# A change to a kernel

A Trainium2 kernel in Tile. Each change is traced through the code before it is run; then its result is given, and at the end why.

## The inputs

From the reference program:

~~~python
D_MODEL = 1024
BATCH = 1
SEQ = 256
DEPTH = 2
D_BRANCH = 512
M_HEADS = 4
M_HEAD_DIM = D_BRANCH // M_HEADS
M_CHUNK = 64
M_CONV = 4
R_BLOCKS = 8
R_BLOCK_DIM = D_BRANCH // R_BLOCKS
R_CONV = 4
R_C = 8.0
A_HEADS = 8
A_HEAD_DIM = D_BRANCH // A_HEADS
IDX_HEADS = 8
IDX_DIM = 64
TOPK_MAX = 256
Q_BLOCK = 128
ROPE_THETA = 10000.0
D_FF = 3 * D_MODEL
FFN_CONV = 3
EPS = 1e-6
IN_SPLITS = (
    2 * D_BRANCH,
    D_BRANCH,
    D_BRANCH,
    M_HEADS,
    M_HEADS,
    D_BRANCH,
    D_BRANCH,
    D_BRANCH,
    D_BRANCH,
    D_BRANCH,
    IDX_HEADS * IDX_DIM,
    IDX_DIM,
    IDX_HEADS,
    3 * D_MODEL,
)
N_IN = sum(IN_SPLITS)
DEPTH_2 = 1
D_MIX = 2 * D_MODEL
D_SSD = D_MIX // 2
D_SC = D_MIX - D_SSD
SSD_HEADDIM = 64
SSD_HEADS = D_SSD // SSD_HEADDIM
SSD_GROUPS = 4
SSD_HPG = SSD_HEADS // SSD_GROUPS
SSD_STATE = 128
SSD_CONV = 4
D_XBC = D_SSD + 2 * SSD_GROUPS * SSD_STATE
CHUNK = 128
SC_GROUPS = 16
SC_CONV = 3
N_META = 16
META_PAD = CHUNK - N_META
def setup_inputs(seed=0):
    out = dict(first_inputs(seed))
    for name, value in second_inputs(seed + 1).items():
        if name != "x":
            out[name + "_2"] = value
    return out
def setup_inputs(seed=0):
    import zlib
    import numpy as np
    out = dict(_drawn_inputs(seed))
    spreads = {}
    factors = {'mlstm_i_bias': 64.0,
     'rglru_b_a': 7.557,
     'rglru_b_x': 3.866,
     'ssd_norm_2': 10.044,
     'sc_norm_2': 11.072,
     'router_group_b_2': 24.818,
     'router_expert_b_2': 39.574,
     'norm_final_2': 8.067,
     'mlstm_conv_b': 2.917,
     'mlstm_norm': 2.784,
     'ssd_conv_b_2': 3.128,
     'norm_ffn_2': 7.451}
    for name, (base, spread) in spreads.items():
        noise = np.random.default_rng([zlib.crc32(name.encode()), seed]).standard_normal(out[name].shape)
        drawn = base * np.exp(spread * noise) if base else spread * noise
        out[name] = __import__('jax').numpy.asarray(drawn.astype(out[name].dtype))
    for name, factor in factors.items():
        out[name] = (out[name] * factor).astype(out[name].dtype)
    return out
~~~

## The kernel

This version passes the check below. Parts that the changes do not touch are left out, as marked.

~~~python
from contextlib import ExitStack
import concourse.bass as bass
import concourse.tile as tile
from concourse import mybir
from concourse._compat import with_exitstack
F32 = mybir.dt.float32
F32R = mybir.dt.float32r
I32 = mybir.dt.int32
BF16 = mybir.dt.bfloat16
AF = mybir.ActivationFunctionType
ALU = mybir.AluOpType
AX = mybir.AxisListType
PSUM = bass.MemoryType.PSUM
T = 256
NM = 16
TT2 = T + NM
D = 1024
KD = 8
EPS = 1e-6
BIG = 1e30
AHEAD = 1000
URGENT = 3000
FIRST = 1000000
ROOT_AT = 1
def dram(ap, offset, dims):
    return bass.AP(tensor=ap.tensor, offset=ap.offset + offset, ap=dims)
@with_exitstack
def tile_two_blocks(ctx: ExitStack, tc: tile.TileContext, I, out, dbg=None):
    nc = tc.nc
    V, S, G, PE = nc.vector, nc.scalar, nc.gpsimd, nc.tensor
    dbg = dbg or {}
    cp = ctx.enter_context(tc.tile_pool(name="cp", bufs=1))
    pp = ctx.enter_context(tc.tile_pool(name="pp", bufs=4, space=PSUM))
    pb = ctx.enter_context(tc.tile_pool(name="pb", bufs=4, space=PSUM))
    sp = ctx.enter_context(tc.tile_pool(name="sp", bufs=2))
    rings = {"raw": [], "whi": [], "wlo": []}
    def open_ring(stack, name, raw, split):
        pool = stack.enter_context(tc.tile_pool(name=name, bufs=1, reuse_waits="tile"))
        for tag, n in (("raw", raw), ("whi", split), ("wlo", split)):
            rings[tag] += [(pool, name + tag, n)] * n
    def ring_tile(tag, cols_, dt):
        pool, name, n = rings[tag].pop(0)
        rings[tag].append((pool, name, n))
        return pool.tile([128, cols_], dt, name=name, bufs=n)
    def close_ring(name):
        for tag in rings:
            rings[tag] = [r for r in rings[tag] if r[1] != name + tag]
    def raw_tile():
        return ring_tile("raw", 2048, F32)
    def split_tiles():
        return ring_tile("whi", 1024, F32R), ring_tile("wlo", 1024, F32R)
    def bank():
        return pp.tile([128, 512], F32, name="mm")
    def cbank():
        return pb.tile([128, 512], F32, name="big")
    def long_sum():
        return [cbank().rearrange("p (m t) -> p m t", m=2) for _ in range(4)]
    def dump(name, ap):
        if name in dbg:
            nc.sync.dma_start(dbg[name], ap)
    X = cp.tile([128, KD, TT2], F32, name="X")
    open_ring(ctx, "ra", 3, 4)
    c0 = ExitStack()
    hp_ = c0.enter_context(tc.tile_pool(name="hp", bufs=1))
    hh = hp_.tile([128, KD, TT2], F32R, name="hh")
    hl = hp_.tile([128, KD, TT2], F32R, name="hl")
    rw = c0.enter_context(tc.tile_pool(name="rw", bufs=4, reuse_waits="tile"))
    def raw4(dt=F32):
        return rw.tile([128, 4 * TT2], dt, name="rw")
    c1 = ExitStack()
    c1p = c1.enter_context(tc.tile_pool(name="c1p", bufs=1))
    ld_stack = ExitStack()
    ld = ld_stack.enter_context(tc.tile_pool(name="ld", bufs=2))
    with tc.tile_pool(name="ini", bufs=1) as ini:
        ji = ini.tile([128, 256], I32, name="ji")
        ident = cp.tile([128, 128], F32, name="ident")
# ... lines 77 to 79 left out
        quarter = cp.tile([128, 128], F32, name="quarter")
        V.memset(quarter, 0.25 / D)
        warm = cp.tile([128, 1], F32, name="warm")
        eps_c = cp.tile([128, 3], F32, name="eps_c")
# ... lines 84 to 86 left out
        rs = cp.tile([128, TT2], F32, name="rs")
        V.memset(rs[:, 0:NM], 1.0)
        ge = ini.tile([128, 256], F32, name="ge")
        V.tensor_scalar(ge, ji, 0.0, None, op0=ALU.is_ge)
        mask_t = c1p.tile([128, 256], F32, name="mask_t")
        V.tensor_scalar(mask_t, ge, 0.5, 2 * BIG, op0=ALU.subtract, op1=ALU.mult)
        vis = []
        for qt in range(2):
            le = ini.tile([128, 256], F32, name=f"le{qt}")
            V.tensor_scalar(le, ji, 128.0 * qt, None, op0=ALU.is_le)
            vq = c1p.tile([128, 128 * (qt + 1)], F32, name=f"vis{qt}")
            V.tensor_scalar(vq, le[:, :128 * (qt + 1)], 1.0, BIG, op0=ALU.subtract, op1=ALU.mult)
            vis.append(vq)
        zero = cp.tile([128, TT2], F32, name="zero")
        V.memset(zero, 0.0)
        kT = c1p.tile([128, 4, T], F32, name="kT")
        kiT = c1p.tile([128, T], F32, name="kiT")
        vext = c1p.tile([128, 2, 4, 130], F32, name="vext")
        V.memset(vext[:, :, :, 128:130], 1.0)
    def mm3(o, wh, wl, xh, xl, start, stop, skip=False):
        PE.matmul(o, lhsT=wh, rhs=xh, start=start, stop=False, skip_group_check=skip)
        PE.matmul(o, lhsT=wh, rhs=xl, start=False, stop=False, skip_group_check=skip)
        PE.matmul(o, lhsT=wl, rhs=xh, start=False, stop=stop, skip_group_check=skip)
    def split(hi, lo, src):
        S.activation(hi, src, AF.Copy)
        V.tensor_tensor(lo, src, hi.bitcast(F32), op=ALU.subtract)
    def wload(src, a, b):
        raw = raw_tile()
        v = raw[:, :a * b].rearrange("p (a b) -> p a b", a=a)
        with tc.high_priority(offset=AHEAD):
            nc.sync.dma_start(v, src)
        return v
    def wsplit(v, a, b):
        hi, lo = split_tiles()
        h = hi[:, :a * b].rearrange("p (a b) -> p a b", a=a)
        l = lo[:, :a * b].rearrange("p (a b) -> p a b", a=a)
        with tc.high_priority(offset=AHEAD):
            split(h, l, v)
        return h, l
    def cols(w, c0, n, r0=0, k=KD):
        return w[r0:r0 + 128 * k, c0:c0 + n].rearrange("(k p) c -> p k c", p=128)
    def normed(k, n0, n1):
        return hh[:, k, n0:n1], hl[:, k, n0:n1]
    def proj(w, c0, consume, n0=NM, n1=TT2, per_k=None, x=normed, bank=bank):
        raw = wload(cols(w, c0, 256), KD, 256)
        wide = n1 - n0 > T
        if wide:
            outs = [bank()[:, :n1 - n0] for _ in range(2)]
        else:
            ps = bank().rearrange("p (m t) -> p m t", m=2)[:, :, :n1 - n0]
            outs = [ps[:, 0], ps[:, 1]]
        ws = {}
        def step(m, k):
            if m not in ws:
                ws[m] = wsplit(raw[:, :, 128 * m:128 * m + 128], KD, 128)
            mm3(outs[m], ws[m][0][:, k], ws[m][1][:, k], *x(k, n0, n1),
                k == 0 and (m == 0 or wide), k == KD - 1, skip=True)
        if per_k:
            for k in range(KD):
                for m in range(2):
                    step(m, k)
                per_k(k)
            for m in range(2 if wide else 0):
                consume(m, outs[m])
        else:
            for m in range(2):
                for k in range(KD):
                    step(m, k)
                if wide:
                    consume(m, outs[m])
        if not wide:
            consume(ps)
    def plain(k):
        pass
    def load_few(parts, n):
        raw = raw_tile()[:, :KD * n].rearrange("p (k c) -> p k c", k=KD)
        c = 0
        for w, c0, m in parts:
            nc.sync.dma_start(raw[:, :, c:c + m], cols(w, c0, m))
            c += m
        hi, lo = (t.rearrange("p (k r c) -> p k r c", k=KD, c=n) for t in split_tiles())
        split(hi, lo, raw[:, :, None, :].to_broadcast([128, KD, 128 // n, n]))
        return (hi.rearrange("p k r c -> p k (r c)"), lo.rearrange("p k r c -> p k (r c)"))
    def proj_few(parts, n, n0, n1, x=normed):
        wh, wl = load_few(parts, n)
        ps = bank()[:, :n1 - n0]
        for k in range(KD):
            mm3(ps, wh[:, k], wl[:, k], *x(k, n0, n1), k == 0, k == KD - 1)
        return ps
    def proj_tok(w, c0, consume):
        ps = [bank(), bank()]
        for c in range(2):
            raw = wload(cols(w, c0, 512, 512 * c, 4), 4, 512)
            for j in range(2):
                wh, wl = wsplit(raw[:, 2 * j:2 * j + 2], 2, 512)
                for tt in range(2):
                    for i in range(2):
                        k = 4 * c + 2 * j + i
                        ts = slice(NM + 128 * tt, NM + 128 * tt + 128)
                        PE.matmul(ps[tt], lhsT=hh[:, k, ts], rhs=wh[:, i], start=k == 0, stop=False)
                        PE.matmul(ps[tt], lhsT=hh[:, k, ts], rhs=wl[:, i], start=False, stop=False)
                        PE.matmul(ps[tt], lhsT=hl[:, k, ts], rhs=wh[:, i], start=False, stop=k == KD - 1)
        for tt in range(2):
            consume(tt, ps[tt])
    def down_step(acc, w2, first, last, rh, rl, done=None):
        raw = wload(w2, 2, 1024)
        ws = [wsplit(raw[:, i:i + 1], 1, 1024) for i in range(2)]
        pairs = [(0, 1), (2, 3), (4, 5), (6, 7)] if last else [range(KD)]
        for p, pair in enumerate(pairs):
            for i in range(2):
                for m in pair:
                    ms = slice(128 * m, 128 * m + 128)
                    mm3(acc[m // 2][:, m % 2], ws[i][0][:, 0, ms], ws[i][1][:, 0, ms], rh[:, i], rl[:, i],
                        first and i == 0 and m % 2 == 0, last and i == 1, skip=True)
            if last:
                if p:
# ... lines 203 to 208 left out
    def flush(keep=0):
        while len(later) > keep:
            f, *a = later.pop(0)
            f(*a)
    def defer(*call):
        flush()
        later.append(call)
    def defer_more(*call):
        later.append(call)
    chains = []
    def tick(n=2):
        for c in chains[:n]:
            if next(c, "end") == "end":
                chains.remove(c)
    def finish(c):
        while c in chains:
            if next(c, "end") == "end":
                chains.remove(c)
    def warm_root(f=AF.Ln):
        tc.keep_in_program_order(S.activation(warm, eps_c[:, 2:3], f))
    def square_sum(ps, lo=NM, hi=TT2, g=None, start=True):
        n = hi - lo
        sums = []
        @urgent
        def step(k):
            if k % 2 == 0:
                sums.append(sp.tile([128, 2, T], F32, name="sq", bufs=2)[:, :, :n])
            if g is not None:
                S.activation(sums[-1][:, k % 2], X[:, k, lo:hi], AF.Square, scale=g[:, k:k + 1])
            elif k % 2:
                S.activation(sums[-1], X[:, k - 1:k + 1, lo:hi], AF.Square)
            if k % 2 and k > 1:
                V.tensor_tensor(sums[0], sums[0], sums.pop(), op=ALU.add)
        def total():
            for i in range(2):
                PE.matmul(ps, lhsT=quarter, rhs=sums[0][:, i], start=start and i == 0, stop=i == 1,
                          skip_group_check=True)
        return step, total
    def at_step(n, f):
        return lambda k: f() if k == n else None
    def inv_root_cols(o, v, add=EPS / 4):
        q, z = (sp.tile([128, 2], F32, name=nm)[:, :v.shape[1]] for nm in ("cq", "cz"))
        S.activation(q, v, AF.Sqrt, bias=eps_c[:, 0:1])
        V.reciprocal(o, q)
        V.scalar_tensor_tensor(z, v, add, o, op0=ALU.add, op1=ALU.mult)
        V.tensor_tensor(z, z, q, op=ALU.add)
        V.reciprocal(o, z)
    def urgent(f):
        def g(*a, **k):
            with tc.high_priority(offset=URGENT):
                return f(*a, **k)
        return g
    def inv_root(o, v, add=EPS / 4, bias=0):
        n = v.shape[1]
        q = sp.tile([128, T], F32, name="rq", bufs=1)[:v.shape[0], :n]
        S.activation(q, v, AF.Ln, bias=eps_c[:v.shape[0], bias:bias + 1])
        S.activation(q, q, AF.Exp, scale=-0.5)
        V.scalar_tensor_tensor(o, v, add, q, op0=ALU.add, op1=ALU.mult)
        V.tensor_tensor(o, o, q, op=ALU.mult)
        V.tensor_scalar(o, o, -0.25, 0.75, op0=ALU.mult, op1=ALU.add)
        V.tensor_tensor(o, o, q, op=ALU.mult)
    def scale_split(g, lo=NM, hi=TT2, ks=range(KD)):
        for k in ks:
            hn = sp.tile([128, T], F32, name="hn", bufs=4)[:, :hi - lo]
            V.scalar_tensor_tensor(hn, X[:, k, lo:hi], g[:, k:k + 1], rs[:, lo:hi], op0=ALU.mult, op1=ALU.mult)
            split(hh[:, k, lo:hi], hl[:, k, lo:hi], hn)
    def scaling(g, k0, n=4):
        def step(k):
            if (k + 1) % (KD // n) == 0:
                scale_split(g, ks=[k0 + k // (KD // n)])
        return step
    class RawSplit:
        def __init__(self, g, before=0):
            self.g, self.lo = g, NM - before
            self.h, self.l = ([raw4(F32R)[:, :4 * (T + before)].rearrange("p (k t) -> p k t", k=4)
                               for _ in range(2)] for _ in range(2))
            if before:
                for q in range(2):
                    for dst, src in ((self.h, hh), (self.l, hl)):
                        S.activation(dst[q][:, :, :before], src[:, 4 * q:4 * q + 4, self.lo:NM].bitcast(F32), AF.Copy)
        def of(self, k, n0=NM, n1=TT2):
            return tuple(r[k // 4][:, k % 4, n0 - self.lo:n1 - self.lo] for r in (self.h, self.l))
        def __call__(self, p):
            with tc.high_priority(offset=URGENT):
                for k in (2 * p, 2 * p + 1):
                    h, l = self.of(k)
                    g = self.g[:, k:k + 1]
                    S.activation(h, X[:, k, NM:], AF.Copy, scale=g)
                    ins = V.scalar_tensor_tensor(l, X[:, k, NM:], g, h.bitcast(F32), op0=ALU.mult, op1=ALU.subtract)
            return ins
    def conv(o, ps, w, b, taps, n):
        if b is None:
            S.activation(o, ps, AF.Copy, scale=w(taps - 1))
        else:
            S.activation(o, ps, AF.Identity, bias=b, scale=w(taps - 1))
        for j in range(1, taps):
            V.scalar_tensor_tensor(o[:, j:n], ps[:, :n - j], w(taps - 1 - j), o[:, j:n],
                                   op0=ALU.mult, op1=ALU.add)
    def log1p_small(o, e, tmp):
        s, s2 = tmp
        V.tensor_scalar(s, e, 2.0, None, op0=ALU.add)
        V.reciprocal(s, s)
        V.tensor_tensor(s, s, e, op=ALU.mult)
        V.tensor_tensor(s2, s, s, op=ALU.mult)
        V.tensor_scalar(o, s2, 1.0 / 17, 1.0 / 15, op0=ALU.mult, op1=ALU.add)
        for d in (13, 11, 9, 7, 5, 3, 1):
            V.tensor_tensor(o, o, s2, op=ALU.mult)
            V.tensor_scalar(o, o, 1.0 / d, None, op0=ALU.add)
        V.scalar_tensor_tensor(o, o, 2.0, s, op0=ALU.mult, op1=ALU.mult)
    def softplus(o, x, tmp):
        e, s, s2 = tmp
        V.tensor_scalar(e, x, -1.0, None, op0=ALU.mult)
        V.tensor_tensor(e, e, x, op=ALU.min)
        S.activation(e, e, AF.Exp)
        log1p_small(o, e, (s, s2))
        V.scalar_tensor_tensor(o, x, 0.0, o, op0=ALU.max, op1=ALU.add)
    def load_params(name, parts, eng=None):
        n = sum(r for r, _ in parts)
        rows = sp.tile([128, 128], F32, name="prow")
# ... lines 328 to 331 left out
        ps = bank()[:, :n]
        PE.transpose(ps, rows[:n], ident[:n, :n])
        pc = cp.tile([128, n], F32, name=name)
        V.tensor_copy(pc, ps)
        res, r0 = [], 0
        for r, _ in parts:
# ... lines 338 to 340 left out
    def vec(ap):
        return ap.rearrange("(m p) -> m p", p=128)
    def mat(ap):
        return ap.rearrange("j (m p) -> (j m) p", p=128)
    with ld_stack:
        xtok = [ld.tile([128, D], F32, name="xtok") for _ in range(2)]
# ... lines 347 to 351 left out
        copies, raws = [], {}
# ... lines 353 to 366 left out
        with first:
            meta = ld.tile([16, D], F32, name="meta")
# ... lines 369 to 373 left out
            pos_i = ld.tile([128, T], I32, name="pos_i")
            with tc.high_priority(offset=FIRST):
                S.dma_start(pos_i, dram(I["positions"], 0, [[0, 128], [1, T]]))
            inv = ld.tile([128, 1], F32, name="inv")
            with tc.high_priority(offset=FIRST):
                S.dma_start(inv, I["inv_freq"])
            ang = ld.tile([128, T], F32, name="ang")
# ... lines 381 to 383 left out
            MAGIC = 12582912.0
            nrd = ld.tile([128, T], F32, name="nrd")
# ... lines 386 to 390 left out
            cos = c1p.tile([128, T], F32, name="cos")
            sin = c1p.tile([128, T], F32, name="sin")
# ... lines 393 to 400 left out
    def params1(l):
        Q = P1[l] = {}
# ... lines 403 to 411 left out
        ifb = Q["ifb"] = cp.tile([128, 8], F32, name=f"ifb{l}")
        G.dma_start(ifb[:, 0:4], dram(I["mlstm_i_bias"][l], 0, [[0, 128], [1, 4]]))
        G.dma_start(ifb[:, 4:8], dram(I["mlstm_f_bias"][l], 0, [[0, 128], [1, 4]]))
        for t_, nm in (("wa", "rglru_w_a"), ("wx", "rglru_w_x")):
            w_ = Q[t_] = b1.tile([128, 4, 128], F32, name=t_)
# ... lines 417 to 420 left out
        sm = b1.tile([128, 3, 4], F32, name="sm")
        splus = b1.tile([128, 4], F32, name="splus")
        nlam = b1.tile([128, 4], F32, name="nlam")
        V.tensor_scalar(nlam, Q["lam"], -1.0, None, op0=ALU.mult)
        softplus(splus, nlam, (sm[:, 0], sm[:, 1], sm[:, 2]))
        for nm, f in (("sc_n", -4.0), ("sc_p", 4.0)):
            Q[nm] = b1.tile([128, 4], F32, name=nm)
            V.tensor_scalar(Q[nm], splus, f, None, op0=ALU.mult)
    def block1(l):
        W = I["w_in"][l]
        g_mix = P1[l]["g_mix"] if l else g0
        cs_r = b1.tile([128, 2, T], F32, name="f2", bufs=6)
        def rope_into(dst, ps, c, s):
            n = ps.shape[1]
            sw = b1.tile([128, 2, T], F32, name="f2", bufs=6)[:, :n]
            for b in range(4):
                a = 32 * (b ^ 1)
                S.activation(sw[32 * b:32 * b + 32], ps[a:a + 32], AF.Copy)
            t1 = b1.tile([128, 2, T], F32, name="f2", bufs=6)[:, :n]
            V.tensor_tensor(t1, ps, c[:, None, :].to_broadcast([128, n, T]), op=ALU.mult)
            V.tensor_tensor(sw, sw, s[:, None, :].to_broadcast([128, n, T]), op=ALU.mult)
            V.tensor_tensor(dst, t1, sw, op=ALU.add)
# ... lines 443 to 449 left out
        def q_root():
            total()
            urgent(inv_root)(rs[:, NM:], st)
            V.tensor_tensor(cs_r[:, 0], cos, rs[:, NM:], op=ALU.mult)
            V.tensor_tensor(cs_r[:, 1], sin, rs[:, NM:], op=ALU.mult)
        def rope_raw(dst):
            return lambda ps: rope_into(dst, ps, cs_r[:, 0], cs_r[:, 1])
        def q1_done(ps):
            rope_raw(qi[:, 0:2])(held[0])
            rope_raw(qi[:, 2:4])(ps)
# ... lines 460 to 464 left out
        proj(W, 4872, q1_done, per_k=at_step(ROOT_AT, q_root), x=raw)
        ps = proj_few([(W, 5128, 64)], 64, NM, TT2, raw)
        rope_raw(kiT[:, None, :])(ps[:, None, :])
        ps = proj_few([(W, 5192, 8), (W, 2048, 8)], 16, NM, TT2, raw)
        msb = b1.tile([16, T], F32, name="f1", bufs=4)
# ... lines 470 to 473 left out
        Q = P1[l]
# ... lines 475 to 478 left out
        def index_chain():
            for qt in range(2):
                n = 128 * (qt + 1)
                acc = b1.tile([128, n], F32, name=f"acc{qt}")
                for hp in (0, 2):
                    for j in range(2):
# ... lines 485 to 489 left out
                        rl = b1.tile([128, 2, T], F32, name="f2", bufs=6)[:, :, :n]
# ... lines 491 to 498 left out
                m8 = b1.tile([128, 8], F32, name="m8", bufs=2)
# ... lines 500 to 504 left out
                bq = b1.tile([128, n], F32, name=f"bias{qt}")
# ... lines 506 to 510 left out
        def attention_chain():
            for qt, h0, nh in ((0, 0, 8), (1, 0, 4), (1, 4, 4)):
# ... lines 513 to 529 left out
                nm = b1.tile([128, 8], F32, name="nm", bufs=2)[:, :nh]
                V.tensor_reduce(nm, s, axis=AX.X, op=ALU.max, negate=True)
                den = b1.tile([128, 8], F32, name="den", bufs=2)[:, :nh]
# ... lines 533 to 541 left out
                for q in range(2):
# ... lines 543 to 545 left out
                    pt = b1.tile([128, 512], F32, name="f2", bufs=6)
# ... lines 547 to 561 left out
        def gate_chain():
            g3 = b1.tile([128, 3, 2, 4], F32, name="g3")
# ... lines 564 to 573 left out
            lfi = b1.tile([4, 2, T], F32, name="f2", bufs=6)
# ... lines 575 to 589 left out
        def rglru_chain():
            for m in range(4):
# ... lines 592 to 595 left out
                tr = b1.tile([128, 2, T], F32, name="f2", bufs=6)
# ... lines 597 to 600 left out
                a2 = b1.tile([128, T], F32, name="f1", bufs=4)
# ... lines 602 to 613 left out
        def mlstm_chain():
            c_s = 0.25 * 128 ** -0.5
            mst = b1.tile([128, 2, 4, 4], F32, name="mst")
            num = f4([128, 2, 4, 128])
            for hp in range(2):
                Ps = []
                for j in range(2):
# ... lines 621 to 623 left out
                    e = b1.tile([128, 384], F32, name="f15", bufs=4)
# ... lines 625 to 635 left out
                for tt in range(2):
# ... lines 637 to 648 left out
                    for j in range(2):
                        h = 2 * hp + j
                        sqm = b1.tile([128, 128], F32, name="sqm", bufs=2)
# ... lines 652 to 671 left out
            for hp in range(2):
# ... lines 673 to 676 left out
                ya = b1.tile([128, 2, T], F32, name="f2", bufs=6)
# ... lines 678 to 681 left out
        w8 = b1.tile([128, 2, 8], F32, name="w8")
        gi = b1.tile([128, 2, 4], F32, name="gi")
        gf = b1.tile([128, 2, 4], F32, name="gf")
        lf = b1.tile([128, 2, 4], F32, name="lf")
        rows = b1.tile([4, 3, T], F32, name="rows")
        bm = b1.tile([128, 2, 8], F32, name="bm")
        em = b1.tile([128, 2, 4], F32, name="em")
        def few_chain():
            ps = cbank()
            for tt in range(2):
                PE.transpose(ps[:, 16 * tt:16 * tt + 16], msb[:, 128 * tt:128 * tt + 128], ident[:16, :16])
            mt = ps[:, :32].rearrange("p (a b) -> p a b", a=2)
            V.tensor_scalar(w8, mt[:, :, 0:8], 8.0 ** -0.5, None, op0=ALU.mult)
            V.tensor_tensor(gi, mt[:, :, 8:12], ifb[:, None, 0:4].to_broadcast([128, 2, 4]), op=ALU.add)
            V.tensor_tensor(gf, mt[:, :, 12:16], ifb[:, None, 4:8].to_broadcast([128, 2, 4]), op=ALU.add)
            yield
            chains.append(gate_chain())
            yield from index_chain()
# ... lines 700 to 713 left out
        yBh, yBl = (fp.tile([128, 4, T], F32R, name=nm, bufs=2) for nm in ("yh", "yl"))
        yCh, yCl = (fp.tile([128, 4, T], F32R, name=nm, bufs=2) for nm in ("yh", "yl"))
        def rx_done(c, ps):
            for j in range(2):
                m = 2 * c + j
                conv(xr[:, m], ps[:, j], lambda tap: rcw[:, 4 * tap + m:4 * tap + m + 1], rcb[:, m:m + 1], 4, T)
# ... lines 720 to 729 left out
        def mqk_done(c, ps):
            for j in range(2):
                m = 2 * c + j
                y = b1.tile([128, T], F32, name="f1", bufs=4)
                conv(y, ps[:, j], lambda tap: mcw[:, 8 * tap + m:8 * tap + m + 1], mcb[:, m:m + 1], 4, T)
                th = b1.tile([128, T], F32, name="f1", bufs=4)
                S.activation(th, y, AF.Tanh, scale=0.5)
                dst = (mq if m < 4 else mk)[:, m % 4]
                V.scalar_tensor_tensor(dst, th, 1.0, y, op0=ALU.add, op1=ALU.mult)
# ... lines 739 to 745 left out
        def mo_done(c, ps):
            o = og[:, 2 * c:2 * c + 2]
            S.activation(o, ps, AF.Tanh, scale=0.5)
            for j in range(2):
                V.tensor_scalar(o[:, j], o[:, j], 1.0, mnm[:, 2 * c + j:2 * c + j + 1], op0=ALU.add, op1=ALU.mult)
# ... lines 751 to 758 left out
        for n, i in enumerate((1, 2, 0)):
# ... lines 760 to 764 left out
            if n == 1:
                yAh, yAl = (fp.tile([128, 4, T], F32R, name=nm, bufs=2) for nm in ("yh", "yl"))
            yh, yl = ((yAh, yAl), (yBh, yBl), (yCh, yCl))[i]
            for mp in range(4):
                mg = mgs[mp // 2][:, 2 * (mp % 2):2 * (mp % 2) + 2]
                th = b1.tile([128, 2, T], F32, name="f2", bufs=6)
# ... lines 771 to 785 left out
                if n == 2:
                    mh = b1.tile([128, 2, T], F32R, name="mh", bufs=2)
                    ml = b1.tile([128, 2, T], F32R, name="ml", bufs=2)
# ... lines 789 to 801 left out
        step, total = square_sum(st)
        def u_root():
            total()
            urgent(inv_root)(rs[:, NM:], st)
        def with_root(ps):
            h = b1.tile([128, 2, T], F32, name="f2", bufs=6)
            V.tensor_tensor(h, ps, rs[:, None, NM:].to_broadcast([128, 2, T]), op=ALU.mult)
            return h
        def g_done(f, pr, ps):
            for j in range(2):
                m = 2 * f + j
                conv(pr[:, j], ps[:, j], lambda tap: fcw[:, 24 * tap + m:24 * tap + m + 1], fcb[:, m:m + 1], 3, T)
            S.activation(pr, pr, AF.Gelu_apprx_tanh)
        def u_done(f, pr, ps):
            if f != 1:
                flush()
            V.tensor_tensor(pr, pr, ps, op=ALU.mult)
            mh = b1.tile([128, 2, T], F32R, name="mh", bufs=2)
            ml = b1.tile([128, 2, T], F32R, name="ml", bufs=2)
            split(mh, ml, pr)
            if f == 11:
                raws["mix"] = RawSplit(*((P1[1]["g_mix"],) if l == 0 else (g12, 2)))
            (defer if f != 1 else defer_more)(down_step, acc, cols(I["ffn_down"][l], 0, D, 256 * f, 2), f == 0, f == 11, mh, ml, raws["mix"])
        raw = raws["ffn"].of
        proj(Wu, 0, held.append, per_k=step, x=raw)
        proj(Wu, 3072, held.append, per_k=at_step(ROOT_AT, u_root), x=raw)
        for f in range(1, 12):
            pr = b1.tile([128, 2, T], F32, name="f2", bufs=6)
            def g1_done(ps):
                pr0 = b1.tile([128, 2, T], F32, name="f2", bufs=6)
                g_done(0, pr0, with_root(held[0]))
                u_done(0, pr0, with_root(held[1]))
                g_done(1, pr, with_root(ps))
            if f == 1:
                proj(Wu, 256, g1_done, per_k=scaling(g_ffn, 0), x=raw)
            else:
                proj(Wu, 256 * f, lambda ps: g_done(f, pr, ps))
                if f == 2:
                    flush(1)
            if f == 1:
                proj(Wu, 3072 + 256, lambda ps: u_done(f, pr, with_root(ps)), per_k=scaling(g_ffn, 4), x=raw)
            else:
                proj(Wu, 3072 + 256 * f, lambda ps: u_done(f, pr, ps))
            if l == 0 and f == 5:
                params1(1)
            if l == 1 and f == 5:
                late_params()
        flush()
        dump(f"x{l}", X)
    P2 = {}
    def late_params():
        j3 = b1.tile([128, 128], I32, name="f1", bufs=4)
# ... lines 854 to 856 left out
        j4 = b1.tile([128, 128], I32, name="f1", bufs=4)
# ... lines 858 to 864 left out
        P2["b"] = load_params("p2b", [(8, vec(I["norm_final"])), (8, vec(I["norm_ffn_2"][0]))])
        for i, nm in enumerate(("dt_bias_2", "A_log_2")):
            G.dma_start(prow2[:, i], dram(I[nm][0], 0, [[0, 128], [1, 16]]))
        for b in range(2):
# ... lines 869 to 875 left out
        V.tensor_tensor(g_f1e, g_f1, g_f1, op=ALU.mult)
        V.tensor_scalar(g_f1e, g_f1e, EPS, None, op0=ALU.add)
        ge = sp.tile([128, 2, 8], F32, name="ge")
# ... lines 879 to 882 left out
        V.tensor_scalar(g_f1e, g_f1e, 0.5, None, op0=ALU.mult)
        V.tensor_tensor(g12, P2["a"][0], P2["b"][0], op=ALU.mult)
        warm_root()
        ps = bank()[:, :NM]
        step, total = square_sum(ps, 0, NM)
        for k in range(KD):
            step(k)
        total()
        inv_root(rs[:, :NM], ps)
        scale_split(P2["a"][0], 0, NM)
        V.memset(rs[:, :NM], 1.0)
    prow2 = cp.tile([128, 2, 16], F32, name="prow2")
    Dcol = cp.tile([128, 8], F32, name="Dcol")
    g12 = cp.tile([128, 8], F32, name="g12")
    g_f1e = cp.tile([128, 8], F32, name="g_f1e")
    rbias = cp.tile([128, 20], F32, name="rbias")
    wr = cp.tile([128, KD, 20], F32, name="wr")
    before = cp.tile([128, 2, 128], BF16, name="before")
    slot = cp.tile([128, 128], F32, name="slot")
    down4 = cp.tile([128, 4], F32, name="down4")
    with c1:
        b1 = c1.enter_context(tc.tile_pool(name="b1", bufs=1, reuse_waits="tile"))
        fp = c1.enter_context(tc.tile_pool(name="fp", bufs=5, reuse_waits="tile"))
        def f5():
            return fp.tile([128, 4 * T], F32, name="f4")
        def r4_():
            return raw4()[:, :4 * T]
        fours = []
        def f4(shape):
            f = fours.pop(0)
            fours.append(f)
            return f().rearrange("p (a b c) -> p a b c", a=shape[1], b=shape[2]) if len(shape) == 4 else \
                f()[:, :shape[1] * shape[2]].rearrange("p (a b) -> p a b", a=shape[1])
        for l in range(2):
            block1(l)
            if "stop" in dbg and dbg["stop"] == l:
                return
    c3 = ctx.enter_context(ExitStack())
    c2 = ExitStack()
    open_ring(c3, "rb", 2, 0)
    b2 = c2.enter_context(tc.tile_pool(name="b2", bufs=1, reuse_waits="tile"))
    W = I["w_in_2"][0]
    g_mix, scv, sbv, ssn, xcw, scn = P2["a"]
    g_f1, g_ffn = P2["b"]
    def roots():
        total()
        urgent(inv_root)(rs[:, NM:], st, EPS * EPS / 4, 1)
        tc.keep_in_program_order(S.activation(na, prow2[:, 1], AF.Exp))
    def residual():
        with tc.issue_after(z_ins[-1].ins):
            inv_root(r1, s1)
        for k in range(KD):
            V.scalar_tensor_tensor(X[:, k, NM:], X[:, k, NM:], g_f1[:, k:k + 1], r1, op0=ALU.mult, op1=ALU.mult)
        dump("xb1", X)
    warm_root()
    st = cbank()[:, :T]
    step, total = square_sum(st, g=g_f1e)
    r1 = b2.tile([128, T], F32, name="r1")
    na = b2.tile([128, 16], F32, name="na")
    s1 = b2.tile([128, T], F32, name="s1")
    Y = b2.tile([128, 16, T], F32, name="Y")
    dtp = b2.tile([128, 3, 16], F32, name="dtp")
    Ar = b2.tile([16, TT2], F32, name="Ar")
    Ak = b2.tile([128, 3, 16], F32, name="Ak")
    xdt = b2.tile([128, 3, D], F32, name="xdt")
    CB = b2.tile([128, 4, 416], F32, name="CB")
    tl = ((0, 128), (128, 256), (256, 272))
    def dt_chain(dts):
        ps = cbank()
        dt = b2.tile([128, 3, 16], F32, name="dt")
# ... lines 953 to 958 left out
        d3 = b2.tile([128, 3, 3, 16], F32, name="d3")
        softplus(dtp, dt, (d3[:, 0], d3[:, 1], d3[:, 2]))
        dA = b2.tile([128, 3, 16], F32, name="dA")
# ... lines 962 to 964 left out
        ps = cbank()[0:16, :TT2]
# ... lines 966 to 969 left out
        ps = cbank()
# ... lines 971 to 975 left out
    def cb_chain():
        yield
        for g in range(4):
            ps = cbank()
            PE.matmul(ps[:, 0:256], lhsT=B2[:, g, 0:128], rhs=C2_[:, g, 16:272], start=True, stop=True)
            PE.matmul(ps[:, 256:400], lhsT=B2[:, g, 128:256], rhs=C2_[:, g, 128:272], start=True, stop=True)
            PE.matmul(ps[0:16, 400:416], lhsT=B2[:, g, 256:272], rhs=C2_[:, g, 256:272], start=True, stop=True)
            S.activation(CB[:, g, 0:400], ps[:, 0:400], AF.Copy, scale=0.25)
            S.activation(CB[0:16, g, 400:416], ps[0:16, 400:416], AF.Copy, scale=0.25)
            if g % 2:
                yield
    def xdt_chain():
        for q in range(2):
            for i, (a, b) in enumerate(tl):
                ps = cbank()[:b - a]
                for m in range(4):
                    PE.transpose(ps[:, 128 * m:128 * m + 128], xs2[q][:, m, a:b], ident)
                V.tensor_tensor(xdt[:b - a, i, 512 * q:512 * q + 512].rearrange("p (h d) -> p h d", d=64),
                                ps.rearrange("p (h d) -> p h d", d=64),
                                dtp[:b - a, i, 8 * q:8 * q + 8][:, :, None].to_broadcast([b - a, 8, 64]), op=ALU.mult)
            yield
    def ssd_decay(m):
        es = []
        for h in (2 * m, 2 * m + 1):
            ab = cbank()[:, :T]
            PE.matmul(ab, lhsT=ident[0:16, h:h + 1].to_broadcast([16, 128]), rhs=Ar[:, NM:], start=True, stop=True)
            e = b2.tile([128, 416], F32, name="se", bufs=4)
# ... lines 1003 to 1011 left out
            V.tensor_tensor(e[0:16, 400:416], e[0:16, 400:416], CB[0:16, h // 4, 400:416], op=ALU.mult)
            es.append(e)
        return es
    def ssd_chain():
        es = ssd_decay(0)
        yield
        for m in range(8):
            nxt = ssd_decay(m + 1) if m < 7 else None
            po = cbank()[:, :T]
            for i, (a, b) in enumerate(tl):
                c0, q0 = (0, 256, 400)[i], (0, 112, 240)[i]
                for j in range(2):
                    h = 2 * m + j
                    PE.matmul(po[64 * j:64 * j + 64, q0:T], lhsT=xdt[:b - a, i, 64 * h:64 * h + 64],
                              rhs=es[j][:b - a, c0:c0 + T - q0], start=i == 0, stop=i == 2, skip_group_check=True)
            V.scalar_tensor_tensor(Y[:, m], xs2[m // 4][:, m % 4, NM:], Dcol[:, m:m + 1], po, op0=ALU.mult, op1=ALU.add)
            es = nxt
            yield
    def xbc_done(m, ps):
        y = b2.tile([128, TT2], F32, name="cy", bufs=3)
        conv(y, ps, lambda tap: scv[:, 16 * tap + m:16 * tap + m + 1], sbv[:, m:m + 1], 4, TT2)
        th = b2.tile([128, TT2], F32, name="cth", bufs=2)
        S.activation(th, y, AF.Tanh, scale=0.5)
        dst = xs2[m // 4][:, m % 4] if m < 8 else (B2[:, m - 8] if m < 12 else C2_[:, m - 12])
        V.scalar_tensor_tensor(dst, th, 1.0, y, op0=ALU.add, op1=ALU.mult)
    def xbc(c):
        proj(W, 1024 + 256 * c, lambda m, ps: xbc_done(2 * c + m, ps), 0, TT2, plain if c == 4 else None)
    held = []
    def sc_units(c):
        x = normed if c else raws["mix"].of
        gcs = [b2.tile([128, 258], F32, name="gc", bufs=3) for _ in range(2)]
        def c_done(m, ps):
            if c == 0:
                held.append(ps)
            else:
                S.activation(gcs[m], ps, AF.Copy)
        proj(W, 4112 + 256 * c, c_done, 14, TT2, step if c == 0 else None, x)
        yield
        def h_done(m, ps):
            if c == 0 and len(held) < 4:
                held.append(ps)
                return
            gc = gcs[m]
            mm_ = 2 * c + m
            if c == 0:
                V.tensor_tensor(gc, held[m], rs[:, 14:], op=ALU.mult)
                V.tensor_tensor(gc, gc, rs[:, 14:], op=ALU.mult)
            V.tensor_tensor(gc, gc, ps, op=ALU.mult)
            y = Y[:, 8 + mm_]
            S.activation(y, gc[:, 2:258], AF.Copy, scale=xcw[:, 16 + mm_:17 + mm_])
            for j in (1, 2):
                V.scalar_tensor_tensor(y, gc[:, 2 - j:258 - j], xcw[:, 8 * (2 - j) + mm_:8 * (2 - j) + mm_ + 1], y,
                                       op0=ALU.mult, op1=ALU.add)
        proj(W, 5136 + 256 * c, h_done, 14, TT2, at_step(ROOT_AT, roots) if c == 0 else None, x)
        yield
        def b_done(ps):
            o = Y[:, 8 + 2 * c:10 + 2 * c]
            if c == 0:
                urgent(scale_split)(g12)
                for m in range(2):
                    h_done(m, held[2 + m])
                V.tensor_tensor(o, o, rs[:, None, NM:].to_broadcast([128, 2, T]), op=ALU.mult)
            V.tensor_tensor(o, o, ps, op=ALU.mult)
        if c == 0:
            proj(W, 3088, b_done, per_k=plain, x=x, bank=cbank)
        else:
            proj(W, 3088 + 256 * c, b_done)
        yield
    for _ in sc_units(0):
        pass
    ps = cbank()[:, :T]
    step, total = square_sum(ps)
    for k in range(KD):
        step(k)
    total()
    S.activation(s1, ps, AF.Copy)
    B2, C2_, *xs2 = (raw4().rearrange("p (k t) -> p k t", k=4) for _ in range(4))
    zw = b2.tile([128, 2, 64], F32, name="zw")
# ... lines 1090 to 1093 left out
    m_a = b2.tile([128, 416], F32, name="m_a")
    ji2 = b2.tile([128, 416], I32, name="ji2")
# ... lines 1096 to 1098 left out
    tc.keep_in_program_order(V.tensor_scalar(m_a, ji2, 0.0, None, op0=ALU.is_ge))
    V.tensor_scalar(m_a, m_a, 0.5, 2 * BIG, op0=ALU.subtract, op1=ALU.mult)
    for c in (4, 5, 6):
        xbc(c)
    ps = proj_few([(W, 3072, 16)], 16, 0, TT2)
    dts = b2.tile([16, TT2], F32, name="dts")
    S.activation(dts, ps[0:16], AF.Copy)
    xbc(7)
    dtc = dt_chain(dts)
    chains.append(dtc)
    chains.append(cb_chain())
    for c in range(4):
        tick()
        xbc(c)
    xdc = xdt_chain()
    chains.append(xdc)
    ssc = None
    n = 0
    for c in (1, 2, 3):
        for _ in sc_units(c):
            tick()
            if n == 1:
                finish(xdc)
                finish(dtc)
                ssc = ssd_chain()
                chains.append(ssc)
            n += 1
    epsg = b2.tile([32, 2], F32, name="epsg")
    V.memset(epsg[:, 0:1], EPS)
    V.memset(epsg[:, 1:2], 16 * EPS)
    def group_stat(ms, rg, ssd):
        st = bank()[0:32, :T]
        for i, m in enumerate(ms):
            sq = sp.tile([128, 2, T], F32, name="sq", bufs=2)[:, 0]
            S.activation(sq, Y[:, m], AF.Square)
            c = m // 2 if ssd else 2 * (m - 8)
            PE.matmul(st, lhsT=zw[:, 1 - ssd, 32 - c:64 - c], rhs=sq, start=i == 0, stop=i == len(ms) - 1)
        S.activation(rg, st, AF.Sqrt, bias=epsg[:, ssd:ssd + 1])
        V.reciprocal(rg, rg)
    def norm_out(p, n, rg):
        yh = b2.tile([128, 2, T], F32R, name="mh", bufs=2)
        yl = b2.tile([128, 2, T], F32R, name="ml", bufs=2)
        for j in range(2):
            m = 2 * p + j
            rb = bank()[:, :T]
            if m < 8:
                PE.matmul(rb, lhsT=ident[0:32, m // 2:m // 2 + 1].to_broadcast([32, 128]), rhs=rg,
# ... lines 1146 to 1156 left out
    def z_done(c, ps):
        o = b2.tile([128, 2, T], F32, name="zs", bufs=2)
        z_ins.append(S.activation(o, ps, AF.Tanh, scale=0.5))
        V.scalar_tensor_tensor(o, o, 1.0, ps, op0=ALU.add, op1=ALU.mult)
        y = Y[:, 2 * c:2 * c + 2]
        V.tensor_tensor(y, y, o, op=ALU.mult)
    rgs = [b2.tile([32, T], F32, name=f"rg{i}") for i in range(2)]
    for c in range(4):
        if c == 2:
            finish(ssc)
        proj(W, 256 * c, lambda ps: z_done(c, ps))
        tick()
        if c == 2:
            residual()
# ... lines 1171 to 1173 left out
    def router_sums(p):
        if not router:
            ps = bank()
            router["st"], router["pr"] = ps[:, 0:2], ps[:, 32:72].rearrange("p (a c) -> p a c", a=2)
        for k in (2 * p, 2 * p + 1):
            sq = sp.tile([128, 2, T], F32, name="sq", bufs=2)[:, 0]
# ... lines 1180 to 1203 left out
    b3 = c3.enter_context(tc.tile_pool(name="b3", bufs=1, reuse_waits="tile"))
    xtok = b3.tile([128, 2, D], F32, name="xtok3")
    utok = b3.tile([128, 2, D], F32, name="utok")
    g_fin = b3.tile([128, D], F32, name="g_fin")
    G.dma_start(g_fin, dram(I["norm_final_2"], 0, [[0, 128], [1, D]]))
    def tokens(dst, src, q):
        for tt in range(2):
            ps = bank()
            for i in range(4):
                PE.transpose(ps[:, 128 * i:128 * i + 128], src(4 * q + i)[:, 128 * tt:128 * tt + 128], ident)
            S.activation(dst[:, tt, 512 * q:512 * q + 512], ps, AF.Copy)
    for q in range(2):
        xg = b3.tile([128, 4, T], F32, name=("yh", "yl")[q])
# ... lines 1217 to 1220 left out
    rc = b3.tile([128, 2], F32, name="rc")
    inv_root_cols(rc, router["st"])
    lg = b3.tile([128, 2, 20], F32, name="lg")
    for tt in range(2):
        V.scalar_tensor_tensor(lg[:, tt], router["pr"][:, tt], rc[:, tt:tt + 1], rbias, op0=ALU.mult, op1=ALU.add)
    r1 = b3.tile([128, 8, 2], F32, name="r1")
    r4 = b3.tile([128, 8, 2, 4], F32, name="r4")
    def b4(x):
        return x[:, :, None].to_broadcast([128, 2, 4])
    def first_max(oh, v, mx):
        V.tensor_tensor(r4[:, 7], v, b4(mx), op=ALU.is_equal)
        V.tensor_tensor(r4[:, 7], r4[:, 7], down4[:, None, :].to_broadcast([128, 2, 4]), op=ALU.mult)
        V.tensor_reduce(r1[:, 7], r4[:, 7], axis=AX.X, op=ALU.max)
        for o in oh:
            V.tensor_tensor(o, r4[:, 7], b4(r1[:, 7]), op=ALU.is_equal)
    gl = lg[:, :, 0:4]
    goh = b3.tile([128, 2, 4], F32, name="goh")
    goh16 = b3.tile([128, 2, 4], BF16, name="goh16")
    gohr = b3.tile([128, 2, 4], F32, name="gohr")
    V.tensor_reduce(r1[:, 0], gl, axis=AX.X, op=ALU.max)
    first_max((goh16, goh), gl, r1[:, 0])
    ps = cbank()
# ... lines 1243 to 1245 left out
    rank = b3.tile([128, 2, 2], F32, name="rank")
    V.tensor_tensor(gohr, goh, b4(rc), op=ALU.mult)
# ... lines 1248 to 1250 left out
        ps = bank()
# ... lines 1252 to 1282 left out
    cw = b3.tile([128, 2, 4], F32, name="cw")
    most = b3.tile([1, 1], F32, name="most")
    mosti = b3.tile([1, 1], I32, name="mosti")
    big = [[cbank() for _ in range(2)] for _ in range(2)]
    def mm3_tok(o, xh, xl, wh, wl, start, stop):
        PE.matmul(o, lhsT=xh, rhs=wh, start=start, stop=False)
        PE.matmul(o, lhsT=xl, rhs=wh, start=False, stop=False)
        PE.matmul(o, lhsT=xh, rhs=wl, start=False, stop=stop)
    def group_in(p, g):
        sel = []
        for tt in range(2):
            s = b3.tile([128, 128], F32, name="sel", bufs=4)
            V.tensor_scalar(s, slot, rank[:, p, tt:tt + 1], gohr[:, tt, g:g + 1], op0=ALU.is_equal, op1=ALU.mult)
            sel.append(s)
        xh = b3.tile([128, KD, 128], F32R, name="xh", bufs=2)
        xl = b3.tile([128, KD, 128], F32R, name="xl", bufs=2)
# ... lines 1299 to 1307 left out
    def group_weights(p, g, sel):
        selt = b3.tile([128, T], F32R, name="selt", bufs=2)
        cs = b3.tile([128, 4], F32, name="cs", bufs=2)
        pt = bank()
        sel1 = []
        for tt in range(2):
            s = b3.tile([128, 128], F32, name="sel1", bufs=2)
# ... lines 1315 to 1322 left out
    def expert_down(acc, e, hth, htl):
        for c in range(2):
            raw = wload(cols(I["expert_w_down_2"][0, e], 0, D, 256 * c, 2), 2, 1024)
            for i in range(2):
                k = 2 * c + i
                wh, wl = wsplit(raw[:, i:i + 1], 1, 1024)
                for q in range(2):
                    cs = slice(512 * q, 512 * q + 512)
                    mm3_tok(acc[q], hth[:, k], htl[:, k], wh[:, 0, cs], wl[:, 0, cs],
                            e % 4 == 0 and k == 0, e % 4 == 3 and k == 3)
    def group_out(acc, selt):
        yh = b3.tile([128, D], F32R, name="yh")
        yl = b3.tile([128, D], F32R, name="yl")
# ... lines 1336 to 1346 left out
    after = []
    def moe_pass(p):
# ... lines 1349 to 1353 left out
        for g in range(4):
# ... lines 1355 to 1358 left out
            for j in range(4):
# ... lines 1360 to 1377 left out
                a = b3.tile([128, 512], F32, name="a", bufs=2)
# ... lines 1379 to 1383 left out
                hth = b3.tile([128, 4, 128], F32R, name="hth", bufs=2)
                htl = b3.tile([128, 4, 128], F32R, name="htl", bufs=2)
# ... lines 1386 to 1396 left out
    fs = b3.tile([128, 2, 3], F32, name="fs")
    rf = b3.tile([128, 2], F32, name="rf")
    def last_norm():
        warm_root(AF.Sqrt)
        y = [b3.tile([128, D], F32, name=nm) for nm in ("yh", "yl")]
        for q in range(2):
            cs = slice(512 * q, 512 * q + 512)
            for tt in range(2):
                sq = b3.tile([128, 512], F32, name="a", bufs=2)
# ... lines 1406 to 1423 left out
_INS = ['x', 'positions', 'norm_mix', 'w_in', 'mlstm_conv_w', 'mlstm_conv_b', 'mlstm_i_bias', 'mlstm_f_bias',
# ... lines 1425 to 1430 left out
_OUTS = [((1, 256, 1024), 'float32')]
def inv_freq():
    import numpy as _np
    f = (10000.0 ** (-_np.arange(0, 64, 2, dtype=_np.float64) / 64)).astype(_np.float32)
    return _np.ascontiguousarray(_np.tile(f, 4)[:, None])
def kernel(**inputs):
# ... lines 1437 to 1443 left out
    for name in _INS + ["inv_freq"]:
        a = inv_freq() if name == "inv_freq" else _np.ascontiguousarray(inputs[name])
        arrays[f"in_{name}_dram"] = a
        args[name] = nc.dram_tensor(f"in_{name}_dram", a.shape, _mybir.dt.from_np(a.dtype), kind="ExternalInput").ap()
    outs = []
    for i, (shape, dtype) in enumerate(_OUTS):
        dt = _mybir.dt.from_np(_np.dtype(dtype))
        outs.append(nc.dram_tensor(f"out_{i}_dram", shape, dt, kind="ExternalOutput").ap())
# ... lines 1452 to 1456 left out
~~~

## The check

Each version is built for the chip and then run in the instruction-level simulator with its race detector on. The run must end, and the outputs must be finite and agree with the reference within bounds. A version can fail by a data race, a semaphore race, a deadlock, NaN or inf, wrong values, a read of memory that it has not written, or a refusal by the build. The simulator fills memory that was never written with NaN and refuses most reads of bytes that still belong to an earlier tile. Tile gives a tile its slot at its first write; tiles of one tag take their slots in the order in which the code first writes them, while other ready work may be reordered; a deadlock over slots is found when the kernel is built. The race detector takes semaphore waits and drains, with what follows from them, as order. Queue order serves between TensorE's matmuls and transposes, except in the row-tile case below; on another engine it does not order a compute instruction's write after an earlier compute instruction's read, whatever the distance. It also counts as data races, when nothing orders them, two engines on one PSUM bank and 32-partition quadrant, reads included; two matmuls from different row tiles of one tiling mode into one bank and quadrant; and two Pool instructions in which different Q7 cores both read or both write the same 16 partitions, the cores being counted from each operand's start partition. A wait on an engine's compute instruction covers its earlier compute instructions. Most reads of SBUF or PSUM bytes last written under another tensor's name are refused, padding included.

## Change 1, to the kernel above

~~~diff
--- before.py
+++ after.py
@@ -226,10 +226,9 @@
                 chains.remove(c)
     def warm_root(f=AF.Ln):
         tc.keep_in_program_order(S.activation(warm, eps_c[:, 2:3], f))
-    def square_sum(ps, lo=NM, hi=TT2, g=None, start=True):
+    def square_sum(ps, lo=NM, hi=TT2, g=None, fast=True):
         n = hi - lo
         sums = []
-        @urgent
         def step(k):
             if k % 2 == 0:
                 sums.append(sp.tile([128, 2, T], F32, name="sq", bufs=2)[:, :, :n])
@@ -241,9 +240,8 @@
                 V.tensor_tensor(sums[0], sums[0], sums.pop(), op=ALU.add)
         def total():
             for i in range(2):
-                PE.matmul(ps, lhsT=quarter, rhs=sums[0][:, i], start=start and i == 0, stop=i == 1,
-                          skip_group_check=True)
-        return step, total
+                PE.matmul(ps, lhsT=quarter, rhs=sums[0][:, i], start=i == 0, stop=i == 1)
+        return (urgent(step) if fast else step), total
     def at_step(n, f):
         return lambda k: f() if k == n else None
     def inv_root_cols(o, v, add=EPS / 4):
@@ -884,7 +882,7 @@
         V.tensor_tensor(g12, P2["a"][0], P2["b"][0], op=ALU.mult)
         warm_root()
         ps = bank()[:, :NM]
-        step, total = square_sum(ps, 0, NM)
+        step, total = square_sum(ps, 0, NM, fast=False)
         for k in range(KD):
             step(k)
         total()
@@ -1043,9 +1041,12 @@
         def c_done(m, ps):
             if c == 0:
                 held.append(ps)
+            elif c == 1:
+                V.tensor_tensor(gcs[m], ps, rs[:, 14:], op=ALU.mult)
             else:
                 S.activation(gcs[m], ps, AF.Copy)
-        proj(W, 4112 + 256 * c, c_done, 14, TT2, step if c == 0 else None, x)
+        proj(W, 4112 + 256 * c, c_done, 14, TT2, (step, scaling(g12, 4), None, None)[c],
+             raws["mix"].of if c < 2 else normed, cbank if c == 1 else bank)
         yield
         def h_done(m, ps):
             if c == 0 and len(held) < 4:
@@ -1067,24 +1068,18 @@
         def b_done(ps):
             o = Y[:, 8 + 2 * c:10 + 2 * c]
             if c == 0:
-                urgent(scale_split)(g12)
                 for m in range(2):
                     h_done(m, held[2 + m])
                 V.tensor_tensor(o, o, rs[:, None, NM:].to_broadcast([128, 2, T]), op=ALU.mult)
             V.tensor_tensor(o, o, ps, op=ALU.mult)
         if c == 0:
-            proj(W, 3088, b_done, per_k=plain, x=x, bank=cbank)
+            proj(W, 3088, b_done, per_k=scaling(g12, 0), x=x, bank=cbank)
         else:
             proj(W, 3088 + 256 * c, b_done)
         yield
-    for _ in sc_units(0):
-        pass
-    ps = cbank()[:, :T]
-    step, total = square_sum(ps)
-    for k in range(KD):
-        step(k)
-    total()
-    S.activation(s1, ps, AF.Copy)
+    sc0, sc1 = sc_units(0), sc_units(1)
+    for u in (sc0, sc0, sc0, sc1):
+        next(u)
     B2, C2_, *xs2 = (raw4().rearrange("p (k t) -> p k t", k=4) for _ in range(4))
     zw = b2.tile([128, 2, 64], F32, name="zw")
     tc.keep_in_program_order(V.memset(zw, 0.0))
@@ -1098,8 +1093,15 @@
     G.iota(ji2[:, 400:416], pattern=[[1, 16]], base=0, channel_multiplier=-1)
     tc.keep_in_program_order(V.tensor_scalar(m_a, ji2, 0.0, None, op0=ALU.is_ge))
     V.tensor_scalar(m_a, m_a, 0.5, 2 * BIG, op0=ALU.subtract, op1=ALU.mult)
-    for c in (4, 5, 6):
+    for c in (4, 5):
         xbc(c)
+    ps = cbank()[:, :T]
+    step, total = square_sum(ps, fast=False)
+    for k in range(KD):
+        step(k)
+    total()
+    S.activation(s1, ps, AF.Copy)
+    xbc(6)
     ps = proj_few([(W, 3072, 16)], 16, 0, TT2)
     dts = b2.tile([16, TT2], F32, name="dts")
     S.activation(dts, ps[0:16], AF.Copy)
@@ -1112,17 +1114,13 @@
         xbc(c)
     xdc = xdt_chain()
     chains.append(xdc)
-    ssc = None
-    n = 0
-    for c in (1, 2, 3):
-        for _ in sc_units(c):
-            tick()
-            if n == 1:
-                finish(xdc)
-                finish(dtc)
-                ssc = ssd_chain()
-                chains.append(ssc)
-            n += 1
+    for n, _ in enumerate(u for c in (1, 2, 3) for u in (sc1 if c == 1 else sc_units(c))):
+        tick()
+        if n == 1:
+            finish(xdc)
+            finish(dtc)
+            ssc = ssd_chain()
+            chains.append(ssc)
     epsg = b2.tile([32, 2], F32, name="epsg")
     V.memset(epsg[:, 0:1], EPS)
     V.memset(epsg[:, 1:2], 16 * EPS)
~~~

### Trace

1. The diff, in order.
 - `square_sum`: parameter `start` becomes `fast`, `step` loses `@urgent` unless `fast`, and `total` loses `skip_group_check` (sq tiles, bank `ps`).
 - `late_params`: `fast=False`.
 - `c_done`: for c == 1, `gcs[m]` is written by `V.tensor_tensor` with `rs[:, 14:]` (PSUM in, SBUF out).
 - c projection: c == 1 takes `scaling(g12, 4)`, raw "mix" operands and `cbank` (tag big).
 - `b_done`: `urgent(scale_split)(g12)` goes; the c == 0 b projection gets `scaling(g12, 0)` (hh, hl, hn).
 - The driver runs three units of sc0 and one of sc1 before the `raw4` views B2, C2_, xs2.
 - The plain square sum for `s1` moves to between xbc(5) and xbc(6), not urgent.
 - The later loop becomes one `enumerate` over sc1's rest and sc_units(2), (3).

2. `square_sum`. Does any caller pass `start`? The printed calls give `ps, 0, NM`, `st`, `st, g=g_f1e` and `ps`; none does. Block1's first call stands in left-out lines, so nothing can be said about it. `start=i == 0, stop=i == 1` equals the old default values. The printed targets are `cbank()[:, :T]` and `bank()[:, :NM]`, tiles of their own, so no other group is open in those banks and dropping the group-check skip has nothing to meet there. `urgent` is looked up at call time, after its definition, as the old decorator was. Closed for the printed lines.

3. sq slots, bufs=2. k=0 makes A, and k=1 squares both halves into it; k=2,3 fill B, add it into A and pop it; k=4,5 fill C in B's slot; k=6,7 fill D. `total` reads A. The sc0 sum is read by `total` inside `roots` during its h projection, before the moved sum makes its A. No cycle: each tile waits only on work traced earlier. In `late_params` only the priority changes, beside the group-check skip of step 2; X's meta columns, the bank and `inv_root` stay put.

4. Coverage of hh. `scaling(g, k0)` with n=4 acts when `(k + 1) % 2 == 0` on `k0 + k // 2`: k=1 gives 0, k=3 gives 1, k=5 gives 2, k=7 gives 3. The b projection of sc0 therefore writes k 0..3, and the c projection of sc1 writes 4..7, columns NM to TT2. Who reads hh before all eight are there? The two projections carrying the writes read `raws["mix"].of`, not hh. The first reader is xbc(4), with `normed` over 0 to 272, traced after `next(sc1)`; all eight slices are then written. The meta columns come from `late_params`. Closed.

5. `rs` and X at those writes. `rs[:, NM:]` comes from `roots` at k=1 of sc0's h projection, traced before the b projection. X changes in `residual`, reached only in the z loop at c == 2, so the scaling, the moved square sum and the raw operands all see one X. Tile tracks these accesses, so losing urgency changes time, not order.

6. Values for c == 1. The raw operand is X times g12 with two leading columns copied from normalized hh. The product lacks the root factor in token columns and needs 1 in the two meta ones; `late_params` ends with `V.memset(rs[:, :NM], 1.0)`. One multiplication by `rs[:, 14:]` therefore finishes the c factor. Does h need another? For c == 1 `x` is `normed`, so h is already scaled, and `h_done` multiplies by rs only for c == 0. For c == 0 both factors are raw, and both multiplications remain. Closed with the right count.

7. Shapes and legality. `of(k, 14, 272)` has lo = 14 and gives 0:258 of the 258 columns stored. `wide` holds since 258 > 256, so each m has its own bank, `start` is k == 0 for both, and after the per_k loop `consume(m, outs[m])` fits `c_done(m, ps)`. The new VectorE instruction has one PSUM input (258 fp32, 1032 bytes in a 2048-byte bank) and one SBUF input, and writes 258 fp32 to `gc`. The Trainium skill's PSUM page allows VectorE at most one PSUM tensor input, which holds here.

8. Banks. sc0 holds four mm tiles in `held` until its `b_done`. Big: st, then the b tile, then two for sc1: four in all against bufs=4. Could sc1 wait on something held by itself? Any block1 occupant is released by work traced earlier; `st` is read in `roots`, the b tile in `b_done`. The moved `ps` is the fifth big tile since st and takes a slot released by reads traced before it. xbc uses mm, whose held tiles are read by `b_done` before. No cycle. Accesses in one bank, projection matmul against VectorE read, are ordered by tile dependency.

9. gc, bufs=3. sc0's two are first written in `h_done` called from `b_done`, and last read there. sc1's two are first written in its `c_done`, later in code; the second takes a released slot. They stay live across xbc until sc1's h unit. sc_units(2) does not start until sc1 is exhausted, so its pair comes afterwards. Three slots suffice.

10. rw, bufs=4. "mix" holds four tiles. Is any read left after B2 and the rest take the slots? The last reader is sc1's c projection, run by `next(u)` before the `raw4()` line; `raws["mix"].of` is chosen for c < 2 only, and c = 2, 3 take `normed`. B2's first write, in xbc(4), waits on matmuls that do not depend on xbc. Closed.

11. Generators and names. sc0 gets three `next` calls, one per yield, and sc1 one, so no StopIteration. The tuple `(step, scaling(g12, 4), None, None)[c]` binds `step` at the call; sc0 reads it before the reassignment, and `total` in `roots` likewise. The loop then sees sc1's h and b, then three units each for c = 2, 3: eight ticks, n = 0..7. At n == 1 `finish(xdc)`, `finish(dtc)` and `ssc` are set, before `finish(ssc)`. The chains read B2, C2_, xs2, written by the xbc calls before them: cb_chain is first ticked after xbc(7), xdt after xbc(3). xbc(6) still precedes `cb_chain`.

12. `s1` is written after xbc(5) and read in `residual`, much later. hn has four slots, each consumed by its `split` at once. No tile or size is added, so space is unchanged.

13. Weighing: no printed line gives a fault. The riskiest new access is sc1's c projection reading "mix" while hh is rewritten half by half; the order of `next(u)` before `raw4()` and before xbc(4) closes it, with the single rs factor closing the values. A left-out caller of `square_sum`, or a slot cycle seen only by the scheduler, is the remaining doubt. The forecast is a pass.

Verdict before the run: it passes the check (chance of passing: 84 in 100).

### Result

The version passed the check.

## Why change 1 passed

A near version read memory that it had not written, or went out of bounds:

~~~text
RuntimeError: Attempt to read data for sbuf tensor Y_11775 (id: 1312) accessed memory that's potentially conflicting with
  - f1_7529 (line 599, id: 871)
  - f1_10443 (line 855, id: 1173)
~~~

From that version to this one:

~~~diff
--- before.py
+++ after.py
@@ -1049,5 +1049,4 @@
              raws["mix"].of if c < 2 else normed, cbank if c == 1 else bank)
         yield
-        yield
         def h_done(m, ps):
             if c == 0 and len(held) < 4:
~~~

The passing version depends on a count. `for u in (sc0, sc0, sc0, sc1): next(u)` drives a generator, so three calls finish sc0's work only if `sc_units` yields once after each of its three projections. It does: c, then h, then `proj(W, 3088, b_done, per_k=scaling(g12, 0), x=x, bank=cbank)`.

For c == 0 `h_done` only appends to `held` when called from the h projection. `Y[:, 8]` and `Y[:, 9]` are first written when `b_done` calls `h_done(m, held[2 + m])`. Without the third unit nobody writes them before they are read.

The near version has a second `yield` after the c projection. Its three calls stop after c, the empty unit and h; sc0 is never resumed. The b projection, and the two Y columns with it, are missing. The message fits: a read of tensor `Y_11775` met bytes still belonging to `f1_7529` and `f1_10443`. The reader is likely `S.activation(sq, Y[:, m], AF.Square)` in `group_stat`, whose calls are left out.

The lost unit also carried `scaling(g12, 0)`, so hh slices 0 to 3 would be stale for `normed`; those bytes are written, so no refusal follows there.

The rule, that most reads of bytes last written under another tensor's name are refused, comes from the check's description and the message.

On a chip. No chip run of this version is shown, and a pass in the simulator leaves that open.

The trace in hindsight. Step 11 decided it: three `next` calls against three yields, with step 4 showing what the third unit writes into hh. Neither followed the first write of `Y[:, 8:10]`, which is what the near run lost.

Step 3 is false for one caller: "k=1 squares both halves into it". With `g=g_f1e`, as in sc0's sum, k=0 squares the first half and k=1 the second; the slot count stands.

The result settles the doubts of step 13 for this build: no left-out caller of `square_sum` failed, and no slot cycle arose. Step 2 rested on a left-out call.

To carry over. Where a loop over a generator is replaced by a fixed number of `next` calls, count its yields against the calls, and list which first writes sit in the last unit.
